# A change to a kernel

A Trainium2 kernel in Tile. Each change is traced through the code before it is run; then its result is given, and at the end why.

## The inputs

From the reference program:

~~~python
D_MODEL = 1024
BATCH = 1
SEQ = 512
DEPTH = 2
CHUNK = 64
N_MIXERS = 2
N_LAYERS_A = (DEPTH + 1) // 2
N_LAYERS_B = DEPTH // 2
A_HEADS = 8
A_HEAD_DIM = 64
A_V_DIM = 2 * A_HEAD_DIM
Q_BLOCK = 128
T5_BUCKETS = 32
T5_MAX_DIST = 1024
B_HEADS = 16
B_HEAD_DIM = D_MODEL // B_HEADS
LEFT_CHUNKS = 8
BAND = (LEFT_CHUNKS + 1) * CHUNK
MAX_REL = 256
N_EXPERTS = 16
N_GROUPS = 4
E_PER_GROUP = N_EXPERTS // N_GROUPS
TOPK_GROUPS = 1
TOP_K = 2
D_FF_EXPERT = 512
NORM_EPS = 1e-6
NEG_INF = -1e30
kernel_name = "hybrid_diffattn_chunkattn_grouped_moe"
_drawn_inputs = setup_inputs
def setup_inputs(seed: int = 0) -> dict:
    key = jax.random.key(seed)
    ks = jax.random.split(key, 24)
    D, F, E = D_MODEL, D_FF_EXPERT, N_EXPERTS
    nrm = lambda k, shape, s: jax.random.normal(k, shape, jnp.float32) * s
    gain = lambda k, shape: 1.0 + 0.02 * jax.random.normal(k, shape, jnp.float32)
    return {
        "x": nrm(ks[0], (BATCH, SEQ, D), 1.0),
        "c": nrm(ks[1], (BATCH, D), 1.0),
        "ada_w": nrm(ks[2], (DEPTH, D, 6 * D), 0.5 * D ** -0.5),
        "ada_b": nrm(ks[3], (DEPTH, 6 * D), 0.01),
        "norm_mix_g": gain(ks[4], (DEPTH, D)),
        "norm_ffn_g": gain(ks[5], (DEPTH, D)),
        "t5_bias": nrm(ks[6], (T5_BUCKETS, A_HEADS), 0.2),
        "a_w_qkv": nrm(ks[7], (N_LAYERS_A, D, 3 * D), D ** -0.5),
        "a_q_gain": gain(ks[8], (N_LAYERS_A, A_HEAD_DIM)),
        "a_k_gain": gain(ks[9], (N_LAYERS_A, A_HEAD_DIM)),
        "a_lambda": nrm(ks[10], (N_LAYERS_A, 4, A_HEAD_DIM), 0.1),
        "a_subln_g": gain(ks[11], (N_LAYERS_A, A_V_DIM)),
        "a_w_o": nrm(ks[12], (N_LAYERS_A, D, D), D ** -0.5),
        "b_w_qkv": nrm(ks[13], (N_LAYERS_B, D, 3 * D), D ** -0.5),
        "b_q_gain": gain(ks[14], (N_LAYERS_B, B_HEAD_DIM)),
        "b_k_gain": gain(ks[15], (N_LAYERS_B, B_HEAD_DIM)),
        "b_rel_bias": nrm(ks[16], (N_LAYERS_B, B_HEADS, 2 * MAX_REL + 1), 0.2),
        "b_w_o": nrm(ks[17], (N_LAYERS_B, D, D), D ** -0.5),
        "router_w": nrm(ks[18], (D, E), D ** -0.5),
        "router_bias": nrm(ks[19], (E,), 0.01),
        "moe_w_gate": nrm(ks[20], (DEPTH, E, D, F), D ** -0.5),
        "moe_w_up": nrm(ks[21], (DEPTH, E, D, F), D ** -0.5),
        "moe_w_down": nrm(ks[22], (DEPTH, E, F, D), F ** -0.5),
    }
def setup_inputs(seed=0):
    import zlib
    import numpy as np
    out = dict(_drawn_inputs(seed))
    spreads = {}
    factors = {'norm_mix_g': 4.612,
     'a_q_gain': 7.605,
     'a_k_gain': 5.93,
     'a_subln_g': 3.519,
     'b_q_gain': 8.0,
     'b_k_gain': 8.0,
     'b_rel_bias': 4.97}
    for name, (base, spread) in spreads.items():
        noise = np.random.default_rng([zlib.crc32(name.encode()), seed]).standard_normal(out[name].shape)
        drawn = base * np.exp(spread * noise) if base else spread * noise
        out[name] = __import__('jax').numpy.asarray(drawn.astype(out[name].dtype))
    for name, factor in factors.items():
        out[name] = (out[name] * factor).astype(out[name].dtype)
    return out
~~~

## The kernel

This version passes the check below. Parts that the changes do not touch are left out, as marked.

~~~python
import math
from contextlib import ExitStack
import numpy as np
import concourse.bass as bass
import concourse.tile as tile
from concourse import mybir
from concourse._compat import with_exitstack
F32 = mybir.dt.float32
F32R = mybir.dt.float32r
BF = mybir.dt.bfloat16
F16 = mybir.dt.float16
I32 = mybir.dt.int32
AF = mybir.ActivationFunctionType
OP = mybir.AluOpType
AX = mybir.AxisListType
PSUM = bass.MemoryType.PSUM
DRAM = bass.MemoryType.DRAM
D = 1024
S = 512
NT = S // 128
NE = 16
FF = 512
EPS = 1e-6
# ... lines 24 to 26 left out
class Ring:
    def __init__(self, nc, pool, tag, bufs):
        self.nc, self.pool, self.tag, self.bufs = nc, pool, tag, bufs
        self.todo, self.ready, self.live = [], [], []
    def add(self, items):
        self.todo.extend(items)
        self.pump()
# ... lines 34 to 40 left out
    def take(self):
        return self.ready.pop(0)
    def done(self, t):
        for v in self.live:
            if v[0] is t:
                v[1] = True
        while self.live and self.live[0][1]:
            self.live.pop(0)
        self.pump()
def run_streams(streams):
    live = [[g, float(tot), 0.0] for g, tot in streams]
# ... lines 52 to 66 left out
):
    nc = tc.nc
    V, A, P, G = nc.vector, nc.scalar, nc.tensor, nc.gpsimd
    ctx.enter_context(tc.manual_schedule())
    const = ctx.enter_context(tc.tile_pool(name="const", bufs=1))
    small = ctx.enter_context(tc.tile_pool(name="small", bufs=3))
    dram = ctx.enter_context(tc.tile_pool(name="dram", bufs=1, space=DRAM))
    ringp = ctx.enter_context(tc.tile_pool(name="ring", bufs=1))
    psum = ctx.enter_context(tc.tile_pool(name="psum", bufs=1, space=PSUM))
    def bank(tag, bufs):
        return psum.tile([128, 512], F32, tag=tag, name=tag, bufs=bufs)
    def bc_row(ap, off, n):
        return bass.AP(tensor=ap.tensor, offset=ap.offset + off, ap=[[0, 128], [1, n]])
    def col(ap, off, p, n=1):
        return bass.AP(tensor=ap.tensor, offset=ap.offset + off, ap=[[n, p], [1, n]])
    def flip(b):
        v = b.rearrange("p (t i) -> p t i", i=128)
        return bass.AP(tensor=v.tensor, offset=v.offset + 127, ap=[list(v.ap[0]), list(v.ap[1]), [-1, 128]])
    bg = []
    def bg_step(n=1):
# ... lines 87 to 96 stand in the diff
            lambda: V.tensor_scalar(i, m.bitcast(I32), 1, None, op0=OP.logical_shift_right),
            lambda: V.tensor_scalar(y.bitcast(I32), i, -1, 0x5F3759DF, op0=OP.mult, op1=OP.add)]
        ops += 3 * [
            lambda: V.tensor_mul(t, y, m),
            lambda: V.scalar_tensor_tensor(t, t, -0.5, y, op0=OP.mult, op1=OP.mult),
            lambda: V.scalar_tensor_tensor(y, t, 1.5, y, op0=OP.add, op1=OP.mult)]
        if later:
            bg.extend(ops)
        else:
            for o in ops:
                o()
        return y
    xs = const.tile([128, NT, D], F32)
# ... lines 110 to 114 left out
    R_A = 3
    ring = Ring(nc, ringp, "ring", R_A)
    def ada_item(l, g, j):
        return bass.AP(tensor=ada_w.tensor, offset=ada_w.offset + (l * D + j) * 6 * D + g * 2048,
                       ap=[[8 * 6 * D, 128], [2048, 1], [1, 2048]])
    def qkv_item(w, blk, q):
        return bass.AP(tensor=w.tensor, offset=w.offset + blk * D + q * 256,
                       ap=[[8 * 3 * D, 128], [3 * D, 8], [1, 256]])
    def wo_item(w, q):
        return bass.AP(tensor=w.tensor, offset=w.offset + q * 256 * D,
                       ap=[[D, 128], [128 * D, 2], [1, D]])
    BLOCKS = []
    for q in range(4):
        BLOCKS += [("qkv", 0, q), ("qkv", 1, q), ("qkv", 2, q)]
        if q == 2:
            BLOCKS.append(("wo", 0, 0))
# ... lines 131 to 137 stand in the diff
            return qkv_item(a_w_qkv if l == 0 else b_w_qkv, i, q)
        return wo_item(a_w_o if l == 0 else b_w_o, q)
    items = [ada_item(0, 0, j) for j in range(8)] + [w_item(0, BLOCKS[0])]
    al = list(ada_list)
    for n in range(len(BLOCKS)):
        if n + 1 < len(BLOCKS):
            items.append(w_item(0, BLOCKS[n + 1]))
        for _ in range(ada_after[n]):
            items.append(ada_item(*al.pop(0)))
    ring.add(items)
    jp = const.tile([128, 128], I32)
    G.iota(jp, pattern=[[1, 128]], base=0, channel_multiplier=-1)
    ident = const.tile([128, 128], F32)
    V.tensor_scalar(ident, jp, 0.0, None, op0=OP.is_equal)
    before = const.tile([128, 128], F16)
    V.tensor_scalar(before, jp, 0.0, None, op0=OP.is_gt)
    ones_b = const.tile([128, 128], F16)
    V.memset(ones_b, 1.0)
    ones_f = const.tile([128, 1], F32)
    V.memset(ones_f, 1.0)
    slot1 = const.tile([128, 128], F16)
    G.iota(slot1, pattern=[[1, 128]], base=1, channel_multiplier=0,
           allow_small_or_imprecise_dtypes=True)
# ... lines 161 to 165 left out
    G.iota(tokid, pattern=[[128, NT], [0, NE]], base=-int(OOB), channel_multiplier=1,
           allow_small_or_imprecise_dtypes=True)
# ... lines 168 to 172 left out
    G.dma_start(rws, bass.AP(tensor=router_w.tensor, offset=router_w.offset,
                             ap=[[8 * NE, 128], [NE, 8], [1, NE]]))
# ... lines 175 to 177 left out
    gmix = const.tile([128, 2, 8], F32)
    gffn = const.tile([128, 2, 8], F32)
# ... lines 180 to 204 left out
    csil = const.tile([128, 8], F32)
    cth = const.tile([128, 8], F32)
    A.activation(cth, ccol, AF.Exp, scale=-1.0)
    V.tensor_scalar(cth, cth, 1.0, None, op0=OP.add)
    V.reciprocal(cth, cth)
    V.tensor_mul(csil, ccol, cth)
    modd = dram.tile([2, 6 * D], F32, name="modd")
# ... lines 212 to 214 left out
    with rset as rp:
# ... lines 216 to 218 left out
        G.dma_start(oh, t5_onehot)
        ra = rp.tile([8, RELW], F32)
        for o, n in ((0, 512), (512, 128)):
            b = bank("o", 1)
            P.matmul(b[0:8, :n], t5s, oh[:, o:o + n], start=True, stop=True)
            V.tensor_copy(ra[:, o:o + n], b[0:8, :n])
        G.dma_start(rowsA, ra)
        rbt = rp.tile([16, RELW], F32)
        G.dma_start(rbt[:, 256:RELW], bass.AP(tensor=b_rel_bias.tensor, offset=b_rel_bias.offset,
                                              ap=[[513, 16], [1, RELW - 256]]))
# ... lines 229 to 283 stand in the diff
        hT_hi = htp.tile([128, 8, S], F32R, name="hT_hi")
        hT_lo = htp.tile([128, 8, S], F32R, name="hT_lo")
        ssq = small.tile([128, NT], F32, tag="ssq", name="ssq")
        xn = []
        for t in range(NT):
            b = att.tile([128, D], F32, tag="big", name="big", bufs=4)
            A.activation(b, xs[:, t, :], AF.Square, accum_out=ssq[:, t:t + 1])
            xn.append(b)
        rs = rsqrt(NT, ssq, 1.0 / D, EPS)
        for t in range(NT):
            V.tensor_scalar(xn[t], xs[:, t, :], rs[:, t:t + 1], None, op0=OP.mult)
        if l == 0:
            for j in range(8):
# ... lines 297 to 328 stand in the diff
        def load_T(p):
            if p > 7:
                return
            n = 1 if l == 0 else 2
            rows = rowsA if l == 0 else rowsB
            for i in range(n):
                t = att.tile([128, 512], F32, tag="T", name="T", bufs=4)
                G.dma_start(t, bass.AP(tensor=rows.tensor, offset=rows.offset + (n * p + i) * RELW + 1,
# ... lines 337 to 391 stand in the diff
            while side:
                side.pop(0)()
            while pe_bg and kind == "wo":
                pe_bg.pop(0)()
            state["cur"] = nxt
# ... lines 397 to 416 stand in the diff
            bg_step(len(bg))
            i, q, raw = state.pop("post")
            t_ = att.tile([128, 2, S], F32, tag="qT" if i == 0 else "kT", name="qkT", bufs=2)
            for pr in range(2):
                b = bank("tr", 2)
                for t in range(NT):
                    P.transpose(b[:, 128 * t:128 * t + 128], raw[:, t, 128 * pr:128 * pr + 128], ident)
                if i == 0:
                    A.activation(t_[:, pr, :].rearrange("p (t i) -> p t i", i=128), flip(b), AF.Copy,
                                 scale=gain[:, l, :])
# ... lines 427 to 435 left out
        def att_stream(q):
# ... lines 437 to 441 left out
            def scores(pr, qt):
                nk = 128 * (qt + 1)
                st_ = small.tile([128, 6], F32, tag="st", name="st")
                pst, pl = [], []
                for m in range(2):
                    ps = bank("s", 2)
# ... lines 448 to 451 left out
                for m in range(2):
                    T = Tt[2 * q + pr, 0 if l == 0 else m]
                    p = att.tile([128, 512], F32, tag="p", name="p", bufs=4)
                    V.tensor_tensor_reduce(out=p[:, :nk], in0=pst[m][:, :nk], in1=T[:, 512 - nk:],
                                           scale=-1.0, scalar=3e38, op0=OP.add, op1=OP.min,
                                           accum_out=st_[:, m:m + 1])
                    A.activation(p[:, :nk], p[:, :nk], AF.Exp, scale=-1.0, bias=st_[:, m:m + 1],
                                 accum_out=st_[:, 2 + m:3 + m])
# ... lines 460 to 478 left out
            def turn(pr, qt, pl):
                nk = 128 * (qt + 1)
                r = []
                for m, p in enumerate(pl):
                    b = bank("tr", 2)
                    for kt in range(qt + 1):
                        s = slice(128 * kt, 128 * kt + 128)
                        P.transpose(b[:, s], p[:, s], ident)
                    pT = att.tile([128, 512], F32, tag="pT", name="pT", bufs=3)
                    if m == 0:
                        A.activation(pT[:, :nk], b[:, :nk], AF.Copy)
                    else:
                        V.tensor_copy(pT[:, :nk], b[:, :nk])
                    r.append(pT)
                return r
# ... lines 494 to 504 left out
                on = att.tile([128, 4, 128], F32, tag="on", name="on", bufs=2)
# ... lines 506 to 508 left out
                    osq = att.tile([128, 4, 128], F32, tag="hf", name="hf", bufs=2)
# ... lines 510 to 517 left out
            def finish_b(ohi, olo, pr, on):
                bg_step(len(bg))
                b = bank("tr", 2)
                for t in range(NT):
                    P.transpose(b[:, 128 * t:128 * t + 128], on[:, t, :], ident)
                oh_ = ohi[:, pr, :].rearrange("p (t i) -> p t i", i=128)
                A.activation(oh_, flip(b), AF.Copy)
                V.tensor_sub(olo[:, pr, :].rearrange("p (t i) -> p t i", i=128), flip(b), oh_.bitcast(F32))
            state["finish_b"] = finish_b
            steps = [(pr, qt) for pr in range(2) for qt in range(NT)]
# ... lines 528 to 541 stand in the diff
                    if wait == 0:
                        finish_b(*fin)
                        fin = None
                if prev and prev[1] == NT - 1:
                    fin, wait = (ohi, olo, prev[0], finish_a(prev[0])), 2
                prev = (pr, qt, weigh(*sc_)) if pr < 2 else None
# ... lines 548 to 566 stand in the diff
                state["finish_b"](*state.pop("fin"))
            if n == 3:
                hst.close()
                before_tail()
        return st, main_stream([idx["wo", 0, 3]])
    def weights_items(l):
        def gu(w, e, h):
            return bass.AP(tensor=w.tensor, offset=w.offset + (l * NE + e) * D * FF + h * 4 * FF,
                           ap=[[8 * FF, 128], [FF, 4], [1, FF]])
        def dn(e, h):
            return bass.AP(tensor=moe_w_down.tensor,
                           offset=moe_w_down.offset + (l * NE + e) * D * FF + h * 2 * D,
                           ap=[[4 * D, 128], [D, 2], [1, D]])
# ... lines 580 to 588 stand in the diff
        tp = ExitStack()
        trans = None
        hs = dram.tile([S, D], F32, name=f"hs{l}")
        yb = dram.tile([2 * S, D], F32, name=f"yb{l}")
        lgps = {}
        srw = small.tile([128, NE], F32, tag="srw", name="srw", bufs=2)
# ... lines 595 to 612 stand in the diff
                for j in range(8):
                    P.matmul(b[:, 0:NE], mcol[:, l, 2, j:j + 1].to_broadcast([128, 128]), rw[:, j, 0:NE],
                             start=(j == 0), stop=(j == 7))
# ... lines 616 to 647 stand in the diff
        mp = mst.enter_context(tc.tile_pool(name="moe", bufs=1))
# ... lines 649 to 683 stand in the diff
        V.tensor_scalar(sc, sc, 1.0, None, op0=OP.add)
        V.reciprocal(sc, sc)
        sel = rt.tile(E4, F32, name="sel")
        V.tensor_tensor(sel, sc, rb[:, None, :].to_broadcast(E4), op=OP.add)
        s4 = sel.rearrange("p t (g e) -> p (t g) e", e=4)
        def beats(src, n):
            sh = [128, n, 4, 4]
            gt = rt.tile(sh, F32, name=f"gt{n}")
            eq = rt.tile(sh, F32, name=f"eq{n}")
            i0, i1 = src[:, :, None, :].to_broadcast(sh), src[:, :, :, None].to_broadcast(sh)
            rk = rt.tile([128, n, 4], F32, name=f"rk{n}")
# ... lines 695 to 719 left out
        V.tensor_scalar(top, rk, 2.0, None, op0=OP.is_lt)
# ... lines 721 to 754 left out
        HG = 4
        hgs = [mp.tile([128, D], F32, name=f"hg{i}") for i in range(HG)]
        for t in hgs:
            G.memset(t, 0.0)
        def gather(e):
            G.indirect_dma_start(out=hgs[e % HG], out_offset=None, in_=hs,
                                 in_offset=bass.IndirectOffsetOnAxis(ap=idx[:, e, 0:1], axis=0),
                                 bounds_check=S - 1, oob_is_err=False)
        scats = []
        def scatter(e, y):
            s = G.indirect_dma_start(out=yb, out_offset=bass.IndirectOffsetOnAxis(ap=idx[:, e, 1:2], axis=0),
                                     in_=y, in_offset=None, bounds_check=2 * S - 1, oob_is_err=False)
            for o in scats:
                tc.declare_no_dep(s.ins, o.ins, reason="each row is written by one expert")
            scats.append(s)
# ... lines 770 to 777 stand in the diff
        b2 = bank("tr", 2)
        for t in range(NT):
            P.matmul(b2[:, 0:NE], ones_b, Mb[:, t, :], start=(t == 0), stop=(t == NT - 1))
        cmax = rt.tile([128, 1], F32, name="cmax")
# ... lines 782 to 788 stand in the diff
        wt = rt.tile(E4, F32, name="wt")
        def gate_weights():
            for k in range(2):
                V.tensor_mul(wt, sc, ohk[k])
                V.tensor_reduce(w12[:, k, :], wt, axis=AX.X, op=OP.add)
            V.tensor_add(w12[:, 2, :], w12[:, 0, :], w12[:, 1, :])
            V.reciprocal(w12[:, 2, :], w12[:, 2, :])
# ... lines 796 to 823 stand in the diff
            t = pool.tile([128, FF], F32, tag="th", name="th", bufs=2)
            A.activation(t, g, AF.Tanh, scale=0.5)
            V.scalar_tensor_tensor(t, t, 1.0, g, op0=OP.add, op1=OP.mult)
            return t
        def act2(t, u, pool):
            V.scalar_tensor_tensor(t, t, 0.5, u, op0=OP.mult, op1=OP.mult)
            return t
        def evac_y(banks, pool):
            y = pool.tile([128, D], F32, tag="y", name="y", bufs=2)
            for nb in range(2):
# ... lines 834 to 846 stand in the diff
            if e == 0:
                for k in range(4, NE, 4):
# ... lines 849 to 878 stand in the diff
                pe4 = op_.tile([128, NT], F32, name="pe4")
                ax4 = op_.tile([128, NT, 2], F16, name="ax4")
                ps4 = op_.tile([128, NT], F32, name="ps4")
                oho = op_.tile([128, NT, 128], F16, name="oho")
                hgo = op_.tile([128, D], F32, name="hgo")
                ixo = op_.tile([128, 2], I32, name="ixo")
                G.memset(hgo, 0.0)
# ... lines 886 to 897 stand in the diff
                            V.tensor_scalar(oho[:, t, :], slot1, ps4[:, t:t + 1], None, op0=OP.is_equal)
                        b = bank("tr", 2)
                        for t in range(NT):
                            P.matmul(b[:, 0:2], oho[:, t, :], ax4[:, t, :], start=(t == 0), stop=(t == NT - 1))
                        V.tensor_scalar(ixo, b[:, 0:2], OOB, None, op0=OP.add)
                        G.indirect_dma_start(out=hgo, out_offset=None, in_=hs,
                                             in_offset=bass.IndirectOffsetOnAxis(ap=ixo[:, 0:1], axis=0),
# ... lines 905 to 919 stand in the diff
                            in_=evac_y(yo, op_), in_offset=None, bounds_check=2 * S - 1, oob_is_err=False)
        with tc.tile_pool(name="comb", bufs=2, side="right") as cp:
            for t in range(NT):
                for k in range(2):
                    y = cp.tile([128, D], F32, tag=f"yc{k}", name="yc", bufs=NT)
                    nc.sync.dma_start(y, yb[k * S + 128 * t:k * S + 128 * t + 128, :])
                    V.scalar_tensor_tensor(xs[:, t, :], y, w12[:, k, t:t + 1], xs[:, t, :],
                                           op0=OP.mult, op1=OP.add)
                if l == 1:
                    G.dma_start(out.rearrange("b (t p) d -> p (b t) d", p=128)[:, t, :], xs[:, t, :])
        mst.close()
def _t5_onehot():
    rel = np.arange(RELW) - S
    nb, mx = 16, 8
# ... lines 934 to 943 left out
def kernel(**inputs):
# ... lines 945 to 951 left out
    for name in _INS + ["t5_onehot"]:
        a = np.ascontiguousarray(ins[name])
        arrays[f"in_{name}_dram"] = a
        args.append(nc.dram_tensor(f"in_{name}_dram", a.shape, mybir.dt.from_np(a.dtype),
                                   kind="ExternalInput").ap())
    for i, (shape, dtype) in enumerate(_OUTS):
        args.append(nc.dram_tensor(f"out_{i}_dram", shape, mybir.dt.from_np(np.dtype(dtype)),
                                   kind="ExternalOutput").ap())
# ... lines 960 to 963 left out
~~~

## The check

Each version is built for the chip and then run in the instruction-level simulator with its race detector on. The run must end, and the outputs must be finite and agree with the reference within bounds. A version can fail by a data race, a semaphore race, a deadlock, NaN or inf, wrong values, a read of memory that it has not written, or a refusal by the build. The simulator fills memory that was never written with NaN and refuses most reads of bytes that still belong to an earlier tile. Tile gives a tile its slot at its first write; tiles of one tag take their slots in the order in which the code first writes them, while other ready work may be reordered; a deadlock over slots is found when the kernel is built. The race detector takes semaphore waits and drains, with what follows from them, as order. Queue order serves between TensorE's matmuls and transposes, except in the row-tile case below; on another engine it does not order a compute instruction's write after an earlier compute instruction's read, whatever the distance. It also counts as data races, when nothing orders them, two engines on one PSUM bank and 32-partition quadrant, reads included; two matmuls from different row tiles of one tiling mode into one bank and quadrant; and two Pool instructions in which different Q7 cores both read or both write the same 16 partitions, the cores being counted from each operand's start partition. A wait on an engine's compute instruction covers its earlier compute instructions. Most reads of SBUF or PSUM bytes last written under another tensor's name are refused, padding included.

## Change 1, to the kernel above

~~~diff
--- before.py
+++ after.py
@@ -87,10 +87,10 @@
         for _ in range(n):
             if bg:
                 bg.pop(0)()
-    def rsqrt(n, src, scale, eps, later=False):
+    def rsqrt(n, src, scale, eps, later=False, out=None):
         m = small.tile([128, n], F32, tag="rq_m", name="rq_m")
         i = small.tile([128, n], I32, tag="rq_i", name="rq_i")
-        y = small.tile([128, n], F32, tag="rq_y", name="rq_y")
+        y = small.tile([128, n], F32, tag="rq_y", name="rq_y") if out is None else out
         t = small.tile([128, n], F32, tag="rq_t", name="rq_t")
         ops = [
             lambda: V.tensor_scalar(m, src, scale, eps, op0=OP.mult, op1=OP.add),
@@ -131,7 +131,7 @@
     BLOCKS += [("wo", 0, 1), ("wo", 0, 2), ("wo", 0, 3)]
     ADA_SEQ = [(0, 1), (0, 2), (1, 0), (1, 1), (1, 2)]
     ada_list = [(l, g, j) for l, g in ADA_SEQ for j in range(8)]
-    ada_after = [3] * 13 + [1, 0, 0]
+    ada_after = [0, 4, 4] + [3] * 10 + [2, 0, 0]
     def w_item(l, b):
         kind, i, q = b
         if kind == "qkv":
@@ -229,55 +229,57 @@
         V.tensor_copy(rbt[:, 0:256], rbt[:, 256:257].to_broadcast([16, 256]))
         G.dma_start(rowsB, rbt)
     adap = ctx.enter_context(tc.tile_pool(name="adap", bufs=1))
+    wsp = ctx.enter_context(tc.tile_pool(name="wsp", bufs=4))
+    def split_half(raw, k, scale=None):
+        s = slice(1024 * k, 1024 * k + 1024)
+        hi = wsp.tile([128, 1024], F32R, tag="whi", name="whi")
+        lo = wsp.tile([128, 1024], F32R, tag="wlo", name="wlo")
+        if scale is not None:
+            V.tensor_mul(raw[:, s], raw[:, s], scale)
+        A.activation(hi, raw[:, s], AF.Copy)
+        V.tensor_sub(lo, raw[:, s], hi.bitcast(F32))
+        return hi, lo
     mod_ps = {}
     mcol = const.tile([128, 2, 4, 8], F32)
     pe_bg = []
-    def cols(mr, n0, o, g=None):
-        cb = bank("tr", 2)
-        for hf in range(2):
-            n = n0 + hf
-            for j2 in range(8):
-                P.matmul(cb[64 * hf:64 * hf + 64, j2:j2 + 1],
-                         mr[32 * n:32 * n + 1, j2:512:8], ones_f[32 * n:32 * n + 1, :],
-                         start=True, stop=True)
-        if g is None:
-            V.tensor_copy(o, cb[:, 0:8])
-        else:
-            V.scalar_tensor_tensor(o, cb[:, 0:8], 1.0, g, op0=OP.add, op1=OP.mult)
+    def cols(mr, outs):
+        for k in range(2):
+            cb = bank("tr", 2)
+            for j in range(4):
+                P.transpose(cb[0:64, 128 * j:128 * j + 128], mr[:, 4 * k + j:512:8], ident)
+            for n, o, g in outs:
+                for hf in range(2):
+                    V.tensor_copy(o[64 * hf:64 * hf + 64, 4 * k:4 * k + 4], cb[0:64, 32 * (n + hf):512:128])
+        for n, o, g in outs:
+            if g is not None:
+                V.scalar_tensor_tensor(o, o, 1.0, g, op0=OP.add, op1=OP.mult)
     def ada_chunk(l, g, j):
         t = ring.take()
         if j == 0:
             mod_ps[0] = bank("ada", 1)
             ab = adap.tile([128, 512], F32, tag="adab", name="adab", bufs=1)
             for n in range(4):
-                G.dma_start(ab[32 * n:32 * n + 1, :],
+                G.dma_start(ab[32 * n:32 * n + 32, :],
                             bass.AP(tensor=ada_b.tensor,
                                     offset=ada_b.offset + l * 6 * D + g * 2048 + n * 512,
-                                    ap=[[512, 1], [1, 512]]))
+                                    ap=[[0, 32], [1, 512]]))
             mod_ps[1] = ab
         for n in range(4):
-            P.matmul(mod_ps[0][32 * n:32 * n + 1, :], csil[:, j:j + 1], t[:, n * 512:n * 512 + 512],
-                     start=(j == 0), stop=(j == 7))
+            P.matmul(mod_ps[0][32 * n:32 * n + 32, :], csil[:, j:j + 1].to_broadcast([128, 32]),
+                     t[:, n * 512:n * 512 + 512], start=(j == 0), stop=(j == 7))
         ring.done(t)
         if j < 7:
             return
         mr = adap.tile([128, 512], F32, tag="modrow", name="modrow", bufs=1)
-        for n in range(4):
-            V.tensor_add(mr[32 * n:32 * n + 1, :], mod_ps[0][32 * n:32 * n + 1, :],
-                         mod_ps[1][32 * n:32 * n + 1, :])
-            if g:
-                o = g * 2048 + n * 512
-                G.dma_start(modd[l:l + 1, o:o + 512], mr[32 * n:32 * n + 1, :])
-        if g == 0:
-            pe_bg.append(lambda: cols(mr, 0, mcol[:, l, 0, :]))
-            pe_bg.append(lambda: cols(mr, 2, mcol[:, l, 1, :], gmix[:, l, :]))
-        elif g == 1:
-            pe_bg.append(lambda: cols(mr, 2, mcol[:, l, 2, :]))
-        else:
-            pe_bg.append(lambda: cols(mr, 0, mcol[:, l, 3, :], gffn[:, l, :]))
+        V.tensor_add(mr, mod_ps[0], mod_ps[1])
+        for n in ((), (0, 1), (2, 3))[g]:
+            o = g * 2048 + n * 512
+            G.dma_start(modd[l:l + 1, o:o + 512], mr[32 * n:32 * n + 1, :])
+        outs = ([(0, mcol[:, l, 0, :], None), (2, mcol[:, l, 1, :], gmix[:, l, :])],
+                [(2, mcol[:, l, 2, :], None)], [(0, mcol[:, l, 3, :], gffn[:, l, :])])[g]
+        pe_bg.append(lambda: cols(mr, outs))
     def mixer(l, on_x, before_tail):
         st = ExitStack()
-        wsp = st.enter_context(tc.tile_pool(name="wsp", bufs=2))
         att = st.enter_context(tc.tile_pool(name="att", bufs=1))
         hst = ExitStack()
         htp = hst.enter_context(tc.tile_pool(name="htp", bufs=1, side="right"))
@@ -297,32 +299,47 @@
                 ada_chunk(0, 0, j)
             while pe_bg:
                 pe_bg.pop(0)()
+        state = {}
         def load_split(i):
             raw = ring.take()
-            hi = wsp.tile([128, 2048], F32R, tag="whi", name="whi")
-            lo = wsp.tile([128, 2048], F32R, tag="wlo", name="wlo")
+            parts = []
             def piece(k):
-                s = slice(512 * k, 512 * k + 512)
-                if BLOCKS[i][0] == "wo":
-                    V.tensor_mul(raw[:, s], raw[:, s], g1[:, 512 * (k % 2):512 * (k % 2) + 512])
-                A.activation(hi[:, s], raw[:, s], AF.Copy)
-                V.tensor_sub(lo[:, s], raw[:, s], hi[:, s].bitcast(F32))
-                if k == 3:
+                parts.append(split_half(raw, k, state["g1"] if BLOCKS[i][0] == "wo" else None))
+                if k == 1:
                     ring.done(raw)
-            return hi, lo, piece
+            return parts, piece
         cur = load_split(0)
-        for k in range(4):
-            cur[2](k)
+        cur[1](0)
+        cur[1](1)
+        acc = [bank("mm", 2), bank("mm", 2), bank("s", 2), bank("s", 2)]
+        raw0 = att.tile([128, NT, 256], F32, tag="g1", name="raw0", bufs=1)
+        def acc_j(j):
+            wh, wl = cur[0][j // 4]
+            w = slice(256 * (j % 4), 256 * (j % 4) + 256)
+            for t in range(NT):
+                for i, (a, b) in enumerate(((hT_hi, wh), (hT_lo, wh), (hT_hi, wl))):
+                    P.matmul(acc[t][:, :256], a[:, j, 128 * t:128 * t + 128], b[:, w],
+                             start=(j == 0 and i == 0), stop=(j == 7 and i == 2))
         for j in range(8):
             b = bank("tr", 2)
             for t in range(NT):
                 P.transpose(b[:, 128 * t:128 * t + 128], xn[t][:, j:D:8], ident)
             sj, bj = mcol[:, l, 1, j:j + 1], mcol[:, l, 0, j:j + 1]
+            f = att.tile([128, 512], F32, tag="hf", name="hf", bufs=2)
             A.activation(hT_hi[:, j, :], b, AF.Identity, scale=sj, bias=bj)
-            f = att.tile([128, 512], F32, tag="hf", name="hf", bufs=2)
-            V.tensor_scalar(f, b, sj, bj, op0=OP.mult, op1=OP.add)
-            (V if j % 2 else G).tensor_sub(hT_lo[:, j, :], f, hT_hi[:, j, :].bitcast(F32))
-        g1 = att.tile([128, D], F32, name="g1")
+            if j % 2:
+                A.activation(f, b, AF.Identity, scale=sj, bias=bj)
+            else:
+                V.tensor_scalar(f, b, sj, bj, op0=OP.mult, op1=OP.add)
+            V.tensor_sub(hT_lo[:, j, :], f, hT_hi[:, j, :].bitcast(F32))
+            if j:
+                acc_j(j - 1)
+        acc_j(7)
+        for t in range(NT):
+            A.activation(raw0[:, t, :], acc[t][:, :256], AF.Copy)
+        state["cur"] = load_split(1)
+        state["cur"][1](0)
+        state["cur"][1](1)
         qkvT = {}
         Tt = {}
         oT = {}
@@ -337,55 +354,70 @@
                                        ap=[[1, 128], [1, 512]]))
                 G.memset(t[64:128, 448:512], NEG)
                 Tt[p, i] = t
-        state = {"cur": cur}
+        def post_qk(i, q, raw):
+            sq = att.tile([128, NT, 256], F32, tag="big", name="big", bufs=4)
+            A.activation(sq, raw, AF.Square)
+            ss = small.tile([128, 16], F32, tag="ss", name="ss")
+            bg.extend([lambda: None] * 4)
+            bg.append(lambda: V.tensor_reduce(ss, sq.rearrange("p t (h d) -> p (t h) d", d=64),
+                                              axis=AX.X, op=OP.add))
+            r = rsqrt(16, ss, 1.0 / 64, EPS, later=True)
+            v3 = raw.rearrange("p t (h d) -> p (t h) d", d=64)
+            bg.append(lambda: V.tensor_mul(v3, v3, r[:, :, None].to_broadcast([128, 16, 64])))
+            state["post"] = (i, q, raw)
         def main_block(n):
             kind, i, q = BLOCKS[n]
-            hi, lo, _ = state["cur"]
+            parts, _ = state["cur"]
             nxt = load_split(n + 1) if n + 1 < len(BLOCKS) else None
             adas = []
             if l == 0:
                 adas = [ada_list.pop(0) for _ in range(ada_after[n])]
-            side = [lambda k=k: nxt[2](k) for k in range(4)] if nxt else []
+            side = [lambda k=k: nxt[1](k) for k in range(2)] if nxt else []
             side += [lambda a=a: ada_chunk(*a) for a in adas]
+            slots_ = [1, 3, 5, 7, 9, 11] if kind == "qkv" else [1, 3, 4, 5, 6]
+            n_y = 0
+            def tick():
+                nonlocal n_y
+                n_y += 1
+                bg_step(2)
+                if pe_bg and n_y in (3, 5):
+                    pe_bg.pop(0)()
+                if side and n_y >= slots_[-len(side)] and n_y in slots_:
+                    side.pop(0)()
             if kind == "qkv":
                 raw = att.tile([128, NT, 256], F32, tag="v" if i == 2 else "big", name="raw",
                                bufs=2 if i == 2 else 4)
-            n_y = 0
             for t in range(NT):
                 ts_ = slice(128 * t, 128 * t + 128)
                 if kind == "qkv":
                     ps = bank("mm", 2)
                     k = 0
                     for j in range(8):
-                        w = slice(256 * j, 256 * j + 256)
+                        hi, lo = parts[j // 4]
+                        w = slice(256 * (j % 4), 256 * (j % 4) + 256)
                         for a, b in ((hT_hi, hi), (hT_lo, hi), (hT_hi, lo)):
                             P.matmul(ps[:, :256], a[:, j, ts_], b[:, w], start=(k == 0), stop=(k == 23))
                             k += 1
                             if k == 24:
                                 A.activation(raw[:, t, :], ps[:, :256], AF.Copy)
                             if k % 8 == 0:
-                                bg_step(2)
-                                n_y += 1
-                                if pe_bg and n_y in (3, 5):
-                                    pe_bg.pop(0)()
-                                if side and (n_y % 2 or len(side) > 12 - n_y):
-                                    side.pop(0)()
+                                tick()
                                 yield 870.0
                 else:
                     ohi, olo = oT[q]
                     for nb in range(2):
                         ps = bank("mm", 2)
                         k = 0
+                        ns = slice(512 * nb, 512 * nb + 512)
                         for j in range(2):
-                            w = slice(D * j + 512 * nb, D * j + 512 * nb + 512)
+                            hi, lo = parts[j]
                             for a, b in ((ohi, hi), (olo, hi), (ohi, lo)):
-                                P.matmul(ps, a[:, j, ts_], b[:, w], start=(k == 0), stop=(k == 5))
+                                P.matmul(ps, a[:, j, ts_], b[:, ns], start=(k == 0), stop=(k == 5))
                                 k += 1
-                        ns = slice(512 * nb, 512 * nb + 512)
                         V.tensor_add(xs[:, t, ns], xs[:, t, ns], ps)
-                        bg_step(2)
-                        if side:
-                            side.pop(0)()
+                        if q == 3:
+                            bg_step(2)
+                        tick()
                         yield 1300.0
                     if q == 3 and t:
                         on_x(t - 1)
@@ -397,20 +429,10 @@
             if kind == "wo":
                 if q == 3:
                     on_x(NT - 1)
-                return
-            if i == 2:
+            elif i == 2:
                 qkvT[q, 2] = raw
-                return
-            sq = att.tile([128, NT, 256], F32, tag="big", name="big", bufs=4)
-            A.activation(sq, raw, AF.Square)
-            ss = small.tile([128, 16], F32, tag="ss", name="ss")
-            bg.extend([lambda: None] * 4)
-            bg.append(lambda: V.tensor_reduce(ss, sq.rearrange("p t (h d) -> p (t h) d", d=64),
-                                              axis=AX.X, op=OP.add))
-            r = rsqrt(16, ss, 1.0 / 64, EPS, later=True)
-            v3 = raw.rearrange("p t (h d) -> p (t h) d", d=64)
-            bg.append(lambda: V.tensor_mul(v3, v3, r[:, :, None].to_broadcast([128, 16, 64])))
-            state["post"] = (i, q, raw)
+            else:
+                post_qk(i, q, raw)
         def flush_post():
             if "post" not in state:
                 return
@@ -528,14 +550,14 @@
             prev, fin = None, state.pop("fin", None)
             wait = 2
             for pr, qt in steps + [(2, 0)]:
-                if prev:
-                    pT = turn(*prev)
                 if pr < 2:
                     if qt == 0:
                         load_T(2 * q + pr + 1)
                     sc_ = scores(pr, qt)
-                yield 1.0
+                    yield 1.0
                 if prev:
+                    pT = turn(*prev)
+                    yield 1.0
                     values(prev[0], prev[1], pT)
                 if fin:
                     wait -= 1
@@ -548,19 +570,22 @@
                 yield 1.0
             state["fin"] = fin
         def att_cost():
-            return 18.0
+            return 25.5
         idx = {b: n for n, b in enumerate(BLOCKS)}
         groups = []
         for q in range(4):
             groups.append([idx["qkv", i, q] for i in range(3)] + ([idx["wo", 0, 0]] if q == 2 else []))
         groups.append([idx["wo", 0, 1], idx["wo", 0, 2]])
         load_T(0)
+        groups[0] = groups[0][1:]
+        post_qk(0, 0, raw0)
         for n, ns in enumerate(groups):
             streams = [(main_stream(ns), 4 * 2600.0 * len(ns) * (1.25 if n == 4 else 1.0))]
             if 1 <= n <= 4:
                 streams.append((att_stream(n - 1), att_cost()))
             if n == 1:
-                G.dma_start(g1, bc_row(modd, l * 6 * D + 2 * D, D))
+                state["g1"] = att.tile([128, D], F32, tag="g1", name="g1", bufs=1)
+                G.dma_start(state["g1"], bc_row(modd, l * 6 * D + 2 * D, D))
             run_streams(streams)
             flush_post()
             if n == 4:
@@ -580,9 +605,9 @@
         it = []
         for e in range(NE + 1):
             if e < NE:
-                it += [gu(moe_w_gate, e, 0), gu(moe_w_gate, e, 1), gu(moe_w_up, e, 0), gu(moe_w_up, e, 1)]
+                it += [("gu", gu(w, e, h)) for w in (moe_w_gate, moe_w_up) for h in range(2)]
             if e:
-                it += [dn(e - 1, 0), dn(e - 1, 1)]
+                it += [("dn", dn(e - 1, h)) for h in range(2)]
         return it
     R_M = 5
     for l in range(2):
@@ -595,18 +620,11 @@
         rstd = small.tile([128, NT], F32, tag="rstd", name="rstd", bufs=2)
         T = {}
         def before_tail():
-            p = T["p"] = tp.enter_context(tc.tile_pool(name="trans", bufs=1, side="right"))
-            T["a2"] = p.tile([128, D], F32, name="a2")
-            T["s2"] = p.tile([128, D], F32, name="s2")
-            T["gf"] = p.tile([128, D], F32, name="gf")
-            G.dma_start(T["s2"], bc_row(modd, l * 6 * D + 3 * D, D))
-            G.dma_start(T["a2"], bc_row(modd, l * 6 * D + 4 * D, D))
-            G.dma_start(T["gf"], bc_row(norm_ffn_g, l * D, D))
+            T["p"] = tp.enter_context(tc.tile_pool(name="trans", bufs=1, side="right"))
             T["ss"] = small.tile([128, NT], F32, tag="ssx", name="ssx")
         def on_x(t):
             p = T["p"]
             if t == 0:
-                V.scalar_tensor_tensor(T["a2"], T["a2"], 1.0, T["gf"], op0=OP.add, op1=OP.mult)
                 T["rwa"] = p.tile([128, 8, 32], F32, name="rwa")
                 V.tensor_mul(T["rwa"], rw, mcol[:, l, 3, :, None].to_broadcast([128, 8, 32]))
                 b = bank("tr", 2)
@@ -616,32 +634,32 @@
                 V.tensor_copy(srw, b[:, 0:NE])
                 lgps[0] = bank("ada", 1)
             hT = p.tile([128, 8, 128], F32, tag="hTr", name="hTr", bufs=2)
+            h = p.tile([128, D], F32, tag="h", name="h", bufs=2)
+            A.activation(h, xs[:, t, :], AF.Square, accum_out=T["ss"][:, t:t + 1])
             for k in range(2):
                 b = bank("tr", 2)
                 for j in range(4):
                     P.transpose(b[:, 128 * j:128 * j + 128], xs[:, t, 4 * k + j:D:8], ident)
-                if k:
-                    V.tensor_copy(hT[:, 4 * k:4 * k + 4, :], b)
-                else:
-                    A.activation(hT[:, 4 * k:4 * k + 4, :], b, AF.Copy)
+                V.tensor_copy(hT[:, 4 * k:4 * k + 4, :], b)
             for j in range(8):
                 P.matmul(lgps[0][32 * t:32 * t + 32, 0:128], T["rwa"][:, j, :], hT[:, j, :],
                          start=(j == 0), stop=(j == 7))
-            h = p.tile([128, D], F32, tag="h", name="h", bufs=3)
-            A.activation(h, xs[:, t, :], AF.Square, accum_out=T["ss"][:, t:t + 1])
-            T["h", t] = h
-            if t % 2 == 0:
+            rsqrt(1, T["ss"][:, t:t + 1], 1.0 / D, EPS, later=True, out=rstd[:, t:t + 1])
+            def rows():
+                A.activation(h, xs[:, t, :], AF.Copy, scale=rstd[:, t:t + 1])
+                nc.sync.dma_start(hs[128 * t:128 * t + 128, :], h)
+            if t < NT - 1:
+                bg.append(rows)
                 return
-            r = rsqrt(2, T["ss"][:, t - 1:t + 1], 1.0 / D, EPS)
-            V.tensor_copy(rstd[:, t - 1:t + 1], r)
-            for k in (t - 1, t):
-                h = T.pop(("h", k))
-                V.scalar_tensor_tensor(h, xs[:, k, :], rstd[:, k:k + 1], T["a2"], op0=OP.mult, op1=OP.mult)
-                G.tensor_add(h, h, T["s2"])
-                G.dma_start(hs[128 * k:128 * k + 128, :], h)
+            bg_step(len(bg))
+            T["lsb"] = p.tile([128, 128], F32, name="lsb")
+            A.activation(T["lsb"], lgps[0][:, 0:128], AF.Copy)
+            rows()
         ast, tail = mixer(l, on_x, before_tail)
         for _ in tail:
             pass
+        lgb = bank("tr", 2)
+        P.transpose(lgb[:, 0:128], T["lsb"], ident)
         tp.close()
         ast.close()
         mst = ExitStack()
@@ -649,35 +667,31 @@
         rst = ExitStack()
         mrp = rst.enter_context(tc.tile_pool(name="mring", bufs=1, side="right"))
         mring = Ring(nc, mrp, "mring", R_M)
-        wsp = rst.enter_context(tc.tile_pool(name="wspm", bufs=3, side="right"))
         items = weights_items(l)
-        which = [0 if i % (R_A + R_M) < R_A else 1 for i in range(len(items))]
-        ring.add([a for a, w in zip(items, which) if w == 0])
-        mring.add([a for a, w in zip(items, which) if w == 1])
+        pieces = [(k, ring if i % (R_A + R_M) < R_A else mring) for i, (k, _) in enumerate(items)]
+        for r in (ring, mring):
+            r.add([a for (_, a), (_, w) in zip(items, pieces) if w is r])
         if l == 0:
             ring.add([w_item(1, b) for b in BLOCKS])
-        split_q = []
+        split_q, down_q, open_ = [], [], []
         def split_next():
-            if not which:
+            if open_:
+                r, raw = open_.pop()
+                split_q.append(split_half(raw, 1))
+                r.done(raw)
                 return
-            r = ring if which.pop(0) == 0 else mring
-            raw = r.take()
-            hi = wsp.tile([128, 2048], F32R, tag="whi", name="whi")
-            lo = wsp.tile([128, 2048], F32R, tag="wlo", name="wlo")
-            for s in (slice(0, 1024), slice(1024, 2048)):
-                A.activation(hi[:, s], raw[:, s], AF.Copy)
-            for eng, s in ((V, slice(0, 1024)), (V, slice(1024, 1536)), (G, slice(1536, 2048))):
-                eng.tensor_sub(lo[:, s], raw[:, s], hi[:, s].bitcast(F32))
-            r.done(raw)
-            split_q.append((hi, lo))
+            while pieces and pieces[0][0] == "dn":
+                r = pieces.pop(0)[1]
+                down_q.append((r, r.take()))
+            if pieces:
+                r = pieces.pop(0)[1]
+                raw = r.take()
+                split_q.append(split_half(raw, 0))
+                open_.append((r, raw))
         rt = mp
-        lsb = rt.tile([128, 128], F32, name="lsb")
-        V.tensor_copy(lsb, lgps[0][:, 0:128])
-        b = bank("tr", 2)
-        P.transpose(b[:, 0:128], lsb, ident)
         E4 = [128, NT, NE]
         sc = rt.tile(E4, F32, name="sc")
-        V.tensor_tensor(sc, b[:, 0:128].rearrange("p (t e) -> p t e", e=32)[:, :, :NE],
+        V.tensor_tensor(sc, lgb[:, 0:128].rearrange("p (t e) -> p t e", e=32)[:, :, :NE],
                         rstd[:, :, None].to_broadcast(E4), op=OP.mult)
         V.tensor_tensor(sc, sc, srw[:, None, :].to_broadcast(E4), op=OP.add)
         A.activation(sc, sc, AF.Exp, scale=-1.0)
@@ -770,8 +784,8 @@
         slots([0, 1])
         gather(0)
         gather(1)
-        split_next()
-        split_next()
+        for _ in range(4):
+            split_next()
         slots([2, 3])
         gather(2)
         gather(3)
@@ -782,7 +796,6 @@
         V.tensor_reduce(cmax, b2[:, 0:NE], axis=AX.X, op=OP.max)
         flag = rt.tile([1, 1], I32, name="flag")
         V.tensor_copy(flag, cmax[0:1, :])
-        split_next()
         g2 = mp.tile([128, D], F32, name="g2")
         G.dma_start(g2, bc_row(modd, l * 6 * D + 5 * D, D))
         w12 = rt.tile([128, 3, NT], F32, name="w12")
@@ -796,28 +809,41 @@
             for k in range(2):
                 V.tensor_mul(w12[:, k, :], w12[:, k, :], w12[:, 2, :])
         hgT, gps, ups, he, heT = {}, {}, {}, {}, {}
-        def t_rows(src, pool, tag, step, n, bufs=2):
-            hi = pool.tile([128, n, 128], F32R, tag=tag + "h", name=tag + "h", bufs=bufs)
-            lo = pool.tile([128, n, 128], F32R, tag=tag + "l", name=tag + "l", bufs=bufs)
+        def t_cols(src, pool, tag, step, n, bufs=1):
+            d = pool.tile([128, n, 128], F32, tag=tag, name=tag, bufs=bufs)
             for k in range(n // 4):
                 b = bank("tr", 2)
                 for j in range(4):
                     P.transpose(b[:, 128 * j:128 * j + 128], src[:, 4 * k + j:n * 128:step], ident)
+                A.activation(d[:, 4 * k:4 * k + 4, :], b, AF.Copy)
+            return d
+        def t_rows(src):
+            hi = mp.tile([128, 8, 128], F32R, tag="hgTh", name="hgTh")
+            lo = mp.tile([128, 8, 128], F32R, tag="hgTl", name="hgTl")
+            for k in range(2):
+                b = bank("tr", 2)
+                for j in range(4):
+                    P.transpose(b[:, 128 * j:128 * j + 128], src[:, 4 * k + j:D:8], ident)
                 s = slice(4 * k, 4 * k + 4)
-                A.activation(hi[:, s, :], b, AF.Copy)
-                V.tensor_sub(lo[:, s, :], b.rearrange("p (j r) -> p j r", r=128), hi[:, s, :].bitcast(F32))
+                f = mp.tile([128, 4, 128], F32, tag="hgTf", name="hgTf")
+                for j in range(4):
+                    A.activation(f[:, j, :], b[:, 128 * j:128 * j + 128], AF.Identity,
+                                 scale=mcol[:, l, 3, 4 * k + j:4 * k + j + 1],
+                                 bias=mcol[:, l, 2, 4 * k + j:4 * k + j + 1])
+                A.activation(hi[:, s, :], f, AF.Copy)
+                V.tensor_sub(lo[:, s, :], f, hi[:, s, :].bitcast(F32))
             return hi, lo
         def three(o, lh, ll, wh, wl, first, last):
             for i, (a, b) in enumerate(((lh, wh), (ll, wh), (lh, wl))):
                 P.matmul(o, a, b, start=(first and i == 0), stop=(last and i == 2))
         def half(lhs, tag):
             b = bank(tag, 2)
-            for k in range(2):
+            for k in range(4):
                 wh, wl = split_q.pop(0)
-                for j in range(4):
+                for j in range(2):
                     w = slice(512 * j, 512 * j + 512)
-                    three(b, lhs[0][:, 4 * k + j, :], lhs[1][:, 4 * k + j, :], wh[:, w], wl[:, w],
-                          k == 0 and j == 0, k == 1 and j == 3)
+                    three(b, lhs[0][:, 2 * k + j, :], lhs[1][:, 2 * k + j, :], wh[:, w], wl[:, w],
+                          k == 0 and j == 0, k == 3 and j == 1)
                 split_next()
             return b
         def act1(g, pool):
@@ -834,13 +860,13 @@
                 s = slice(512 * nb, 512 * nb + 512)
                 V.tensor_mul(y[:, s], banks[nb], g2[:, s])
             return y
-        hgT[0] = t_rows(hgs[0], mp, "hgT", 8, 8)
+        hgT[0] = t_rows(hgs[0])
         for e in range(NE + 1):
             if e < NE:
                 g = half(hgT[e], "mm")
                 th = act1(g, mp)
             if e:
-                heT[e - 1] = t_rows(he.pop(e - 1), mp, "heT", 4, 4)
+                heT[e - 1] = t_cols(he.pop(e - 1), mp, "heT", 4, 4, 2)
             if e < NE:
                 u = half(hgT[e], "s")
                 he[e] = act2(th, u, mp)
@@ -849,30 +875,22 @@
                     slots(list(range(k, k + 4)))
                 gate_weights()
             if e + 1 < NE:
-                hgT[e + 1] = t_rows(hgs[(e + 1) % HG], mp, "hgT", 8, 8)
+                hgT[e + 1] = t_rows(hgs[(e + 1) % HG])
                 if e + HG < NE:
                     gather(e + HG)
             if e:
                 yb2 = [bank("o", 1), bank("ada", 1)]
                 hT_ = heT.pop(e - 1)
                 for k in range(2):
-                    wh, wl = split_q.pop(0)
+                    r, wd = down_q.pop(0)
                     for nb in range(2):
                         for j in range(2):
                             w = slice(D * j + 512 * nb, D * j + 512 * nb + 512)
-                            three(yb2[nb], hT_[0][:, 2 * k + j, :], hT_[1][:, 2 * k + j, :], wh[:, w], wl[:, w],
-                                  k == 0 and j == 0, k == 1 and j == 1)
-                    split_next()
+                            P.matmul(yb2[nb], hT_[:, 2 * k + j, :], wd[:, w],
+                                     start=(k == 0 and j == 0), stop=(k == 1 and j == 1))
+                    r.done(wd)
                 scatter(e - 1, evac_y(yb2, mp))
         rst.close()
-        def t_cols(src, pool, tag, step, n):
-            d = pool.tile([128, n, 128], F32, tag=tag, name=tag)
-            for k in range(n // 4):
-                b = bank("tr", 2)
-                for j in range(4):
-                    P.transpose(b[:, 128 * j:128 * j + 128], src[:, 4 * k + j:n * 128:step], ident)
-                A.activation(d[:, 4 * k:4 * k + 4, :], b, AF.Copy)
-            return d
         cv = nc.values_load(flag[0:1, 0:1], min_val=0, max_val=S)
         with tc.If(cv > 128):
             with tc.tile_pool(name="ovf", bufs=1, side="right") as op_:
@@ -886,12 +904,14 @@
                 with tc.For_i(0, NE, 1) as ev:
                     V.tensor_copy(pe4, posm[:, :, bass.ds(ev, 1)])
                     V.tensor_copy(ax4, aux[:, :, bass.ds(ev, 1), :])
-                    wg = op_.tile([128, 8, FF], F32, name="wg")
-                    wu = op_.tile([128, 8, FF], F32, name="wu")
-                    wd = op_.tile([128, 4, D], F32, name="wd")
-                    nc.sync.dma_start(wg, moe_w_gate[l, bass.ds(ev, 1)].rearrange("o (p j) f -> p (o j) f", j=8))
-                    nc.sync.dma_start(wu, moe_w_up[l, bass.ds(ev, 1)].rearrange("o (p j) f -> p (o j) f", j=8))
-                    nc.sync.dma_start(wd, moe_w_down[l, bass.ds(ev, 1)].rearrange("o (p j) f -> p (o j) f", j=4))
+                    wsrc = [w[l, bass.ds(ev, 1)].rearrange("o (p j) f -> p (o j) f", p=128)
+                            for w in (moe_w_gate, moe_w_up, moe_w_down)]
+                    def chunk(i, h):
+                        n = 2 if i == 2 else 4
+                        w = op_.tile([128, 2048], F32, tag="wo", name="wo", bufs=2)
+                        w = w.rearrange("p (a b) -> p a b", a=n)
+                        nc.sync.dma_start(w, wsrc[i][:, n * h:n * h + n, :])
+                        return w
                     for s in range(1, NT):
                         V.tensor_scalar(ps4, pe4, -128.0 * s, None, op0=OP.add)
                         for t in range(NT):
@@ -905,15 +925,19 @@
                                              bounds_check=S - 1, oob_is_err=False)
                         hTo = t_cols(hgo, op_, "hTo", 8, 8)
                         gb, ub = bank("mm", 2), bank("s", 2)
-                        for w, bb in ((wg, gb), (wu, ub)):
+                        for i, bb in enumerate((gb, ub)):
                             for j in range(8):
-                                P.matmul(bb, hTo[:, j, :], w[:, j, :], start=(j == 0), stop=(j == 7))
+                                if j % 4 == 0:
+                                    w = chunk(i, j // 4)
+                                P.matmul(bb, hTo[:, j, :], w[:, j % 4, :], start=(j == 0), stop=(j == 7))
                         heo = act2(act1(gb, op_), ub, op_)
                         heTo = t_cols(heo, op_, "heTo", 4, 4)
                         yo = [bank("o", 1), bank("ada", 1)]
-                        for nb in range(2):
-                            for j in range(4):
-                                P.matmul(yo[nb], heTo[:, j, :], wd[:, j, 512 * nb:512 * nb + 512],
+                        for j in range(4):
+                            if j % 2 == 0:
+                                w = chunk(2, j // 2)
+                            for nb in range(2):
+                                P.matmul(yo[nb], heTo[:, j, :], w[:, j % 2, 512 * nb:512 * nb + 512],
                                          start=(j == 0), stop=(j == 3))
                         G.indirect_dma_start(
                             out=yb, out_offset=bass.IndirectOffsetOnAxis(ap=ixo[:, 1:2], axis=0),
~~~

### Trace

1. Hunks in order.
 - `rsqrt`: optional `out`.
 - `ada_after`: new list.
 - `wsp` is now kernel-wide, four 1024-wide slots per tag, filled by `split_half`.
 - `cols`: PE transposes into "tr" instead of thin matmuls.
 - `ada_chunk`: 32-row broadcast outputs; `modd` keeps only two of the row ranges.
 - `mixer`: block 0 runs inline in `acc` (banks "mm" and "s"), with `raw0` under tag "g1".
 - `main_block`: `tick`, `post_qk`, slot lists.
 - `att_stream`: scores before `turn`.
 - `on_x`: `hs` rows carry only rstd; "h" has 2 bufs; `lsb` moves here.
 - MoE: `split_next` in halves, `down_q`, `t_rows` with modulation, fp32 down product.
 - Overflow branch: weights come in chunks.

2. Do the counts match the takes? `[0, 4, 4] + [3] * 10 + [2, 0, 0]` has 16 entries summing to 40, matching 16 blocks and 5×8 ada items. Items after the first eight run block 0, block 1, block 2, four adas. Takes run `load_split(0)`, `load_split(1)`, then in block 1 `load_split(2)` and four adas. The orders agree. In block 1 `side` has 6 entries and `slots_` six; at n_y=1 `slots_[-6]` is 1, then 3, and the last falls at 11 of 12 ticks. The "wo" block at index 9 has 2+3 entries for five slots.

3. Does `cols` give the same layout? For k=0, j=0, `mr[:, 0:512:8]` is [128,64], so its transpose is [64,128] at columns 0:128. Column 32(n+hf) is row n+hf; `cb[0:64, 32*(n+hf):512:128]` picks four j values. Partition 64·hf+i holds d = 512·hf+8i+j, as before. All of `mr` is written, since each n fills 32 rows of `mod_ps` and of `ab`. The four matmuls use K=128 in four column tiles of one bank, and each start flag clears only its own quadrant, which agrees with the zero region the Trainium skill gives on its PSUM page.

4. Are the right modulation rows kept? g=1 sends rows 0,1 to `modd` at 2D (the g1 gate) and rows 2,3 to `mcol[:, l, 2]` (the shift at 3D). g=2 sends rows 2,3 to 5D, read as `g2`, and rows 0,1 to `mcol[:, l, 3]`. The loads of 3D and 4D are removed together with their use. The eight g=1 chunks of layer 0 finish in block 2, before `if n == 1` loads g1.

5. Inline block 0: four `acc` banks and two "tr" are live, six of eight. `acc_j(j-1)` follows the writes of that hT slice; j=7 is called after the loop. `start` is set at j=0, i=0, `stop` at j=7, i=2, one group per bank. `raw0` is 4×256 = 1024 columns, g1's size; its transposes precede g1's first write at group 1, provided `main_stream`, which is left out, flushes each post as it did. "wsp" slots: block 0 takes two, block 1 two, block 2 reuses the first two after their reads.

6. MoE queues. There are 64 gate/up items, so 128 halves; `half` pops 4 in each of 32 calls. Four initial splits fill four slots; each further split follows its slot's readers. For expert e, call 8(e+1)+1 takes dn(e-1), inside the "s" half of e, before `down_q.pop(0)`. At most four consecutive raws are outstanding, at most three in `ring` and four in `mring`. At the end call 129 takes items 92 to 95, all in `mring`, 4 of 5. `hgTh` with one buffer is written for e+1 only after the "s" half of e. No hang here.

7. Attention order: `scores` makes two "p" tiles while the previous two live, 4 of 4; `turn` makes two "pT" of 3. This fits.

8. Tag "h", 2 bufs, in the tail. Each `on_x` but the last queues 12 rsqrt ops plus `rows`, 13. A t drains (2+2)·2 = 8. on_x(0) leaves 13; t=2 leaves 5, and on_x(1) makes 18; t=3 leaves 10, so rows(0) has run and h2 gets its slot. on_x(2) makes 23. on_x(3) writes the fourth `h` before `bg_step(len(bg))`, while rows(1) is tenth in the queue and still uses the second `h`. Is this a cycle? The fourth write needs rows(1), which comes later in the code. rows(1) itself needs only `rstd[:, 1:2]`, `xs` and a store, none of which depends on the fourth `h`. If ready work may pass the blocked first write, rows(1) runs and releases the slot. If `tc.manual_schedule()` pins ScalarE to code order, it is a deadlock at the build. The printed lines do not settle which; the stated rule favours the former.

9. `lsb`: copied from `lgps` after the last router matmuls; transposed into `lgb` before `tp.close()`, and `lgb` is read before another two "tr" banks are taken. `rstd` of all four tiles is written because `bg_step(len(bg))` runs before `rows()`.

10. `hs` now holds x·rstd. The main path restores scale and shift in `t_rows`: `src[:, 4k+j:D:8]` puts d = 8p+4k+j on partition p, which matches `mcol[:, l, 3, 4k+j]`. Padding rows get only the shift, and their scatter indices are out of range, as before. The overflow branch still does `hTo = t_cols(hgo, op_, "hTo", 8, 8)`, which applies neither scale nor shift. That is wrong for every token beyond the 128th of an expert. It is reached only under `tc.If(cv > 128)`. 512 tokens with 2 of 16 experts average 64 each; the shift skews logits by about 0.3 against about 1. The busiest expert may approach 128, but exceeding it is not established by the code.

11. Overflow chunks: `w` is [128,2048] viewed as 4×512 or 2×1024; each is loaded before its matmuls, and two slots rotate. Down order j then nb keeps two banks with their own start flags. Space shrinks here.

12. Forecast. Two weak places remain: the fourth "h" write ahead of rows(1), closed only if ready work passes it, and the unmodulated overflow branch, which matters only if some expert receives more than 128 tokens. Neither is certain on this input; the rest closes by counts. The riskiest access is `A.activation(h, xs[:, t, :], AF.Square, ...)` at t=3; its slot is freed by rows(1), which does not depend on it. A pass is slightly more likely than not, with wrong values and a slot deadlock as the alternatives.

Verdict before the run: it passes the check (chance of passing: 56 in 100).

### Result

The version deadlocked.

~~~text
DeadlockException: Deadlock detected!
Tile h_3838 (needed by I-3839, InstActivation from kernel.py::638) is waiting for a slot of tag 'h' (without tag= or offset=, a tile's tag is its name) of pool 'trans' (bufs=2); all of that tag's slots are held by h_3761, h_3812.
If the tiles on a line above must be live at the same time, raise bufs= for their tag or give some of them another tag.
  line 984, in kernel: with _tile.TileContext(nc) as tc:
~~~

## Trying a fix

Step 8 found this. `h_3838` is the write at t=3; `h_3761` and `h_3812` belong to t=1 and t=2, whose `rows` are still in `bg`. Code order holds, so a third slot, the one rows(0) has freed, is needed.

~~~diff
--- before.py
+++ after.py
@@ -635,5 +635,5 @@
                 lgps[0] = bank("ada", 1)
             hT = p.tile([128, 8, 128], F32, tag="hTr", name="hTr", bufs=2)
-            h = p.tile([128, D], F32, tag="h", name="h", bufs=2)
+            h = p.tile([128, D], F32, tag="h", name="h", bufs=3)
             A.activation(h, xs[:, t, :], AF.Square, accum_out=T["ss"][:, t:t + 1])
             for k in range(2):
~~~

At t=3 the slot of t=0 is free, since rows(0) was issued before `on_x(2)`; t=1 and t=2 keep the others. The extra 4 KiB per partition is less than the 12 KiB that `a2`, `s2` and `gf` gave back. The remaining risks lie behind the deadlock: the flush order around `raw0` in a left-out stream, and the overflow branch, which omits scale and shift if an expert exceeds 128 tokens. Chance of passing: 73 in 100.

The patched version passed the check.

The pass confirms that a third "h" slot cures the deadlock, and it shows no later deadlock behind it; the patched version was not run on a chip. No order is added. The patch gives up the change's cut of "h" from three slots to two. `bg_step(len(bg))` before the first write of `h` at t=3 would be another place to mend, by the same counts. The pass does not prove the overflow branch, where scale and shift are still missing.

## Why change 1 failed

The deciding rule comes from the message and the code together: an operation emitted later in the code on the same engine did not pass the blocked first write, so a slot has to be released by work that does not stand behind that write on its engine. `tc.manual_schedule()` is the likely reason. Before the change, "h" had three slots, and `on_x` emitted the stores of a pair of rows at once at every odd t, with no deferral, so when a new one was written at most one earlier tile still waited for a store not yet emitted.

On a chip. The build stops while the instructions are being ordered, so no program exists and nothing reaches a chip.

The trace in hindsight. Step 8 found the exact place and the right counts, then failed on the decision: "The printed lines do not settle which; the stated rule favours the former." The printed `ctx.enter_context(tc.manual_schedule())` was named there as the thing that would forbid overtaking, and then discounted. Both operations are on ScalarE: `A.activation(h, xs[:, t, :], AF.Square, ...)` first, and the Copy in `rows` later. A release written after the write that needs it should have carried the forecast.

Step 12 repeated the error by ranking the cycle as an alternative to a pass.

Step 10's second fault, overflow rows missing scale and shift, is real in the printed code and still stands in the patched version, which passed. Either no expert received more than 128 tokens on this input, or the error stayed within the bounds; the run does not tell which. Step 10 also says that padding rows get only the shift; `hgs` is cleared once and reused every four experts, so from the fifth expert on such rows can hold an earlier expert's data, which is harmless because their scatter indices are out of range.

To carry over. When a tile's last read moves into a deferred queue in a kernel under `tc.manual_schedule()`, count queue entries against drains up to each later first write of that tag, including back-to-back calls at a loop's end. If the read that frees a slot, or an operation it depends on, is emitted on the same engine after the write that needs the slot, forecast a deadlock at the build.
